# A change to a kernel

A Trainium2 kernel in Tile. Each change is traced through the code before it is run; then its result is given, and at the end why.

## The inputs

From the reference program:

~~~python
D_MODEL = 1024
BATCH = 1
SEQ = 1024
DEPTH = 1
PLE_DIM = 256
BRANCH_WIDTH = D_MODEL // 2
N_BRANCH = 3
FOX_HEAD_DIM = 64
FOX_HEADS = BRANCH_WIDTH // FOX_HEAD_DIM
FOX_WIDTH = FOX_HEADS * FOX_HEAD_DIM
FOX_BLOCK = 128
SC_WIDTH = BRANCH_WIDTH
SC_KERNEL = 3
DN_HEAD_DIM = 128
DN_HEADS = BRANCH_WIDTH // DN_HEAD_DIM
DN_WIDTH = DN_HEADS * DN_HEAD_DIM
DN_CONV = 4
DN_CHUNK = 64
D_FF = 128 * ((8 * D_MODEL // 3 + 127) // 128)
FFN_CONV = 3
EPS = 1e-6
IN_SIZES = (3 * FOX_WIDTH, FOX_HEADS, 3 * SC_WIDTH, 3 * DN_WIDTH, DN_HEADS, DN_HEADS, DN_WIDTH, N_BRANCH * D_MODEL)
IN_WIDTH = sum(IN_SIZES)
kernel_name = 'hybrid_fox_shortconv_gdn_parallel_block'
~~~

The reference program's inputs, by name, type and shape:

~~~text
x: float32 [1, 1024, 1024]
p: float32 [1, 1, 1024, 256]
g_mix: float32 [1, 1024]
w_in: float32 [1, 1024, 8208]
b_fox_f: float32 [1, 8]
fox_q_gain: float32 [1, 64]
fox_k_gain: float32 [1, 64]
sc_conv_w: float32 [1, 3, 512]
dn_conv_w: float32 [1, 4, 1536]
dn_a_log: float32 [1, 4]
dn_dt_bias: float32 [1, 4]
dn_norm_gain: float32 [1, 128]
w_branch: float32 [1, 3, 512, 1024]
w_o: float32 [1, 1024, 1024]
g_ffn: float32 [1, 1024]
w_up: float32 [1, 1024, 5632]
ffn_conv_w: float32 [1, 3, 5632]
w_down: float32 [1, 2816, 1024]
g_ple: float32 [1, 1024]
w_ple_gate: float32 [1, 1024, 1024]
w_ple: float32 [1, 256, 1024]
~~~

## The kernel

This version passes the check below. Parts that the changes do not touch are left out, as marked.

~~~python
from contextlib import ExitStack, contextmanager
import concourse.bass as bass
import concourse.tile as tile
from concourse import mybir
from concourse._compat import with_exitstack
F32 = mybir.dt.float32
F32R = mybir.dt.float32r
AF = mybir.ActivationFunctionType
ALU = mybir.AluOpType
AX = mybir.AxisListType
P = 128
T = 1024
D = 1024
KT = D // P
NF = 22
EPS = 1e-6
BIG = 1e30
LOG2E = 1.4426950408889634
LN2_HI, LN2_LO = 0.693145751953125, 1.4286068203094172e-6
ROUND = 1.5 * 2**23
# ... lines 21 to 26 stand in the diff
        "fox": [["", "", "", "s"],
                ["k", "gs", "", ""],
                ["", "", "", ""],
                ["", "v", "", ""],
                ["ks", "", "k", "k"],
                ["", "", "g", ""],
                ["", "", "", "s"],
                ["v", "s", "g", ""]]}
NB = (slice(0, 512), slice(512, 1024))
C_G1, C_G2, C_G3, C_QG, C_KG, C_SC, C_DN, C_NG, C_FF = 0, 8, 16, 24, 25, 26, 38, 86, 87
NCOL = C_FF + 132
U_FQ, U_FK, U_FV, U_SB, U_SC, U_SV, U_DN, U_Z, U_GT = 0, 4, 8, 12, 16, 20, 24, 36, 40
@with_exitstack
def hybrid_block(ctx: ExitStack, tc: tile.TileContext, I, out, dbg=None):
    nc = tc.nc
    dbg = dbg or {}
    V, S, G, Q = nc.vector, nc.scalar, nc.gpsimd, nc.sync
    uid = [0]
    def nm(s):
        uid[0] += 1
        return f"{s}_{uid[0]}"
    cp = ctx.enter_context(tc.tile_pool(name="cp", bufs=1))
    wp = ctx.enter_context(tc.tile_pool(name="wp", bufs=2))
    xp = ctx.enter_context(tc.tile_pool(name="xp", bufs=16))
    dr = ctx.enter_context(tc.tile_pool(name="dr", bufs=1, space=bass.MemoryType.DRAM))
    scopes, homes = [], {}
    @contextmanager
    def phase(name, psum=None, **roles):
        with ExitStack() as es:
            def pool(n, **k):
                return es.enter_context(tc.tile_pool(name=n, bufs=1, reuse_waits="tile", **k))
            sb = pool(name)
            ps = pool(name + "p", space=bass.MemoryType.PSUM) if psum else None
            old = dict(homes)
            homes.update({r: (sb, n) for r, n in roles.items()})
            homes.update({r: (ps, n) for r, n in (psum or {}).items()})
            scopes.append(sb)
            yield
            scopes.pop()
            homes.clear()
            homes.update(old)
    def pt(tag, bufs, w=512, dt=F32):
        pool, n = homes.setdefault(tag, (scopes[-1], bufs))
        return pool.tile([P, w], dt, tag=tag, name=nm(tag), bufs=n)
    def bank(role):
        pool, n = homes[role]
        return pool.tile([P, 512], F32, tag=role, name=nm(role), bufs=n)
    def mmb():
        return bank("mm")
    def smb():
        return bank("sm")
    def evb():
        return bank("ev")
    def tmp(role="tmp", dt=F32, w=512):
        return pt(role if role in homes else "tmp", 0, 516, dt)[:, 0:w]
    def small(n):
        return cp.tile([P, 8], F32, tag="small", name=nm("small"), bufs=24)[:, 0:n]
    def const(shape, dt, name):
        return cp.tile(shape, dt, tag=name, name=name)
    S.preload_act_table_set("natural_log_exp_and_others")
    cst = const([P, 7, P], F32, "cst")
    cols = const([P, NCOL], F32, "cols")
    rows = const([P, 16], F32, "rows")
    Q.dma_start(cols, I["cols"])
    ident, Uf, maskI, maskS, caus, bdf, off32 = (cst[:, i, :] for i in range(7))
    ones_r = const([P, P], F32R, "ones_r")
# ... lines 93 to 114 stand in the diff
            for j in range(kts):
                h, l = mov[j]
                wh, wl = w[(koff + j) // 4]
                sl = slice((koff + j) % 4 * P, (koff + j) % 4 * P + P)
                mm(ps, wh[:, sl], h[:, NB[nb]], j == 0, False)
# ... lines 120 to 125 stand in the diff
        if t is None:
            t = tmp("t") if w == 512 else small(w)
        S.activation(t, ps, AF.Ln, scale=scale)
        S.activation(y, t, AF.Exp, scale=-0.5)
        S.activation(t, y, AF.Square)
        V.scalar_tensor_tensor(out=t, in0=t, scalar=(0.5 if neg else -0.5) * scale, in1=ps, op0=ALU.mult, op1=ALU.mult)
        return t, y
    def newton(o, t, y, neg=False):
        V.scalar_tensor_tensor(out=o, in0=t, scalar=-1.5 if neg else 1.5, in1=y, op0=ALU.add, op1=ALU.mult)
    def norm_operand(kt, x, c):
        h, l = (xp.tile([P, T], F32R, tag="xg", name=nm("xg")) for _ in range(2))
        for nb in range(2):
            S.activation(h[:, NB[nb]], x[:, NB[nb]], AF.Copy, scale=col(c + kt))
            V.scalar_tensor_tensor(out=l[:, NB[nb]], in0=x[:, NB[nb]], scalar=col(c + kt),
                                   in1=h.bitcast(F32)[:, NB[nb]], op0=ALU.mult, op1=ALU.subtract)
        return h, l
    def sumsq(acc, x, first, eng=(G, G)):
        for nb in range(2):
            if first:
                S.activation(acc[nb], x[:, NB[nb]], AF.Square)
            else:
                sq = tmp("sq")
                S.activation(sq, x[:, NB[nb]], AF.Square)
                eng[nb].tensor_tensor(out=acc[nb], in0=acc[nb], in1=sq, op=ALU.add)
    def make_rstd(acc):
        r = cp.tile([P, T], F32, tag="rs", name=nm("rs"))
        for nb in range(2):
            h, l = tmp("h", F32R), tmp("l", F32R)
            S.activation(h, acc[nb], AF.Copy)
            V.scalar_tensor_tensor(out=l, in0=acc[nb], scalar=D * EPS / P, in1=h.bitcast(F32),
                                   op0=ALU.add, op1=ALU.subtract)
            ps = smb()
            mm(ps, ones_r, h, True, False)
            mm(ps, ones_r, l, False, True)
            newton(r[:, NB[nb]], *rsqrt(ps, 1.0 / D))
        return r
    ydr = [[dr.tile([P, T], F32, tag=f"y{b}{j}", name=f"y{b}{j}") for j in range(4)] for b in range(3)]
    ydn = dr.tile([P, 4, T], F32, tag="ydn", name="ydn")
    qdr = dr.tile([P, 4, T], F32, tag="qdr", name="qdr")
    kdr = dr.tile([P, 4, T], F32, tag="kdr", name="kdr")
# ... lines 166 to 171 stand in the diff
                                          ("beta", "eG", "eGt", "kdx", "nbe", "ssqq"))
    bd_r = const([P, P], F32R, "bd_r")
    U_r = const([P, P], F32R, "U_r")
    early = {}
    def first_norm():
        ones_f = pt("ones_f", 1, P)
        V.memset(ones_f, 1.0)
        V.tensor_copy(ones_r, ones_f)
        wsr, wsp = pt("wsr", 1, P), pt("wsp", 1, 256, F32R)
        pair = wsp.rearrange("p (k t c) -> p k t c", t=2, c=16)
        Q.dma_start(wsr, I["wsm"])
        S.activation(pair[:, :, 0], wsr.rearrange("p (k c) -> p k c", c=16), AF.Copy)
        V.tensor_tensor(out=pair[:, :, 1], in0=wsr.rearrange("p (k c) -> p k c", c=16),
                        in1=pair[:, :, 0].bitcast(F32), op=ALU.subtract)
        acc = [pt("acc", 2) for _ in range(2)]
        xr, xg = [pt("xr", 8, T) for _ in range(KT)], []
        for kt in range(KT):
            Q.dma_start(xr[kt], I["xT"][kt])
            xg.append(norm_operand(kt, xr[kt], C_G1))
            if kt == 1:
                early[U_FQ] = wload(I["win"][U_FQ])
        Q.dma_start(cst, I["cst"])
        Q.dma_start(rows, I["rows"])
# ... lines 195 to 197 left out
        for nb in range(2):
            for kt in range(KT):
                h, l = xg[kt]
                for n, x in ((32, h), (16, l)) if kt == 0 else ((16, l), (32, h)):
                    mm(few[nb][:n], wsp[:, kt * 32 : kt * 32 + n], x[:, NB[nb]], kt == 0 and n == 32,
                       kt == KT - 1 and n == 32)
        for kt in range(KT):
            sumsq(acc, xr[kt], kt == 0, (V, G))
        return xg, make_rstd(acc), few
    def exp32(x):
        n, r, k = (pt(t, 1, x.shape[-1]) for t in ("en", "er", "Yz"))
        k = k.bitcast(mybir.dt.int32)
        V.tensor_scalar(out=x, in0=x, scalar1=87.0, scalar2=-87.0, op0=ALU.min, op1=ALU.max)
        V.tensor_scalar(out=n, in0=x, scalar1=LOG2E, scalar2=ROUND, op0=ALU.mult, op1=ALU.add)
        V.tensor_scalar(out=n, in0=n, scalar1=-ROUND, scalar2=None, op0=ALU.add)
        V.tensor_scalar(out=k, in0=n, scalar1=127.0, scalar2=None, op0=ALU.add)
        V.tensor_scalar(out=k, in0=k, scalar1=23, scalar2=None, op0=ALU.logical_shift_left)
        V.scalar_tensor_tensor(out=r, in0=n, scalar=-LN2_HI, in1=x, op0=ALU.mult, op1=ALU.add)
        V.scalar_tensor_tensor(out=r, in0=n, scalar=-LN2_LO, in1=r, op0=ALU.mult, op1=ALU.add)
        V.tensor_scalar(out=x, in0=r, scalar1=1.0 / 5040, scalar2=None, op0=ALU.mult)
        for c in (720, 120, 24, 6, 2, 1):
            V.scalar_tensor_tensor(out=x, in0=x, scalar=1.0 / c, in1=r, op0=ALU.add, op1=ALU.mult)
        V.scalar_tensor_tensor(out=x, in0=x, scalar=1.0, in1=k.bitcast(F32), op0=ALU.add, op1=ALU.mult)
    def few_logits(few):
        sm32 = pt("sm32", 1, T)
        for nb, ps in enumerate(few):
            V.tensor_tensor(out=sm32[:32, NB[nb]], in0=ps[:32], in1=rs[:32, NB[nb]], op=ALU.mult)
# ... lines 225 to 230 left out
        V.tensor_tensor(out=smt, in0=smt, in1=both[:, :, 1], op=ALU.add)
        return smt
    def scalars(smt):
# ... lines 234 to 241 left out
        V.scalar_tensor_tensor(out=Y[:, :, 0:8], in0=smt[:, :, 0:8], scalar=-1.0,
                               in1=rows[:, 0:8].unsqueeze(1).to_broadcast([P, 8, 8]),
                               op0=ALU.mult, op1=ALU.subtract)
        V.tensor_tensor(out=Y[:, :, 8:12], in0=smt[:, :, 12:16],
                        in1=rows[:, 8:12].unsqueeze(1).to_broadcast([P, 8, 4]), op=ALU.add)
        V.scalar_tensor_tensor(out=Ye, in0=Y, scalar=-1.0, in1=Y, op0=ALU.mult, op1=ALU.min)
# ... lines 248 to 251 left out
        V.tensor_scalar(out=z, in0=e, scalar1=2.0, scalar2=None, op0=ALU.add)
        V.reciprocal(z, z)
        V.scalar_tensor_tensor(out=z, in0=z, scalar=2.0, in1=e, op0=ALU.mult, op1=ALU.mult)
        V.scalar_tensor_tensor(out=q, in0=z, scalar=0.25, in1=z, op0=ALU.mult, op1=ALU.mult)
        V.tensor_scalar(out=a, in0=q, scalar1=1.0 / 17, scalar2=None, op0=ALU.mult)
        for c in (15, 13, 11, 9, 7, 5, 3):
            V.scalar_tensor_tensor(out=a, in0=a, scalar=1.0 / c, in1=q, op0=ALU.add, op1=ALU.mult)
        V.scalar_tensor_tensor(out=a, in0=a, scalar=1.0, in1=z, op0=ALU.add, op1=ALU.mult)
        V.scalar_tensor_tensor(out=y[:, 0:96], in0=y[:, 0:96], scalar=0.0, in1=a, op0=ALU.max, op1=ALU.add)
        lf = flat("er")
        V.tensor_scalar(out=byc(lf)[:, 0:8, :], in0=Y[:, :, 0:8].rearrange("p t c -> p c t"), scalar1=-1.0,
                        scalar2=None, op0=ALU.mult)
        V.scalar_tensor_tensor(out=byc(lf)[:, 8:12, :], in0=Y[:, :, 8:12].rearrange("p t c -> p c t"), scalar=-1.0,
                               in1=ye[:, 96:100].unsqueeze(2).to_broadcast([P, 4, 8]), op0=ALU.mult, op1=ALU.mult)
        lfh, lfl = (pt(n, 1, 96, F32R) for n in ("lfh", "lfl"))
        split(lfh, lfl, lf[:, 0:96])
        V.tensor_scalar(out=beta, in0=smt[:, :, 8:12].rearrange("p t c -> p c t"), scalar1=-80.0, scalar2=None,
                        op0=ALU.max)
        S.activation(beta, beta, AF.Exp, scale=-1.0)
        S.activation(beta, beta, AF.Ln, bias=1.0)
        S.activation(beta, beta, AF.Exp, scale=-1.0)
        ptot, pg = smb(), smb()
        for m, o in ((ones_r, ptot), (U_r, pg)):
            mm(o[:, 0:96], m, lfh, True, False)
            mm(o[:, 0:96], m, lfl, False, True)
# ... lines 277 to 279 left out
        for t in range(7):
            V.tensor_tensor(out=cpre[:, 0:8, t + 1], in0=cpre[:, 0:8, t], in1=tot[:, 0:8, t], op=ALU.add)
        V.tensor_tensor(out=gall, in0=pg[:, 0:96].rearrange("p (c t) -> p c t", t=8), in1=cpre, op=ALU.add)
# ... lines 283 to 286 left out
        Q.dma_start(cdr.rearrange("c (t i) -> (c t) i", i=P), gt[:96])
        S.activation(eG, Gc, AF.Exp)
        S.activation(eGt, tot[:, 8:12, :], AF.Exp)
        V.tensor_tensor(out=kdx, in0=tot[:, 8:12, :], in1=Gc, op=ALU.subtract)
        S.activation(kdx, kdx, AF.Exp)
        V.scalar_tensor_tensor(out=nbe, in0=eG, scalar=-1.0, in1=beta, op0=ALU.mult, op1=ALU.mult)
    def sq_sum(x, m, eps, q):
        h, l = tmp("h", F32R), tmp("l", F32R)
        S.activation(h, x, AF.Square)
        G.tensor_tensor(out=q, in0=x, in1=x, op=ALU.mult)
        V.scalar_tensor_tensor(out=l, in0=q, scalar=eps, in1=h.bitcast(F32), op0=ALU.add, op1=ALU.subtract)
        ps = evb()
        mm(ps, m, h, True, False)
        mm(ps, m, l, False, True)
        return ps
    def conv_in(nb, prev, k):
        cv = tmp("cv", w=516)
        if nb == 0:
            G.memset(cv[:, 0 : k - 1], 0.0)
        else:
            G.tensor_copy(cv[:, 0 : k - 1], prev[:, 512 : 512 + k - 1])
        return cv
    def conv_out(cv, c0, k):
        o = tmp("o")
        S.activation(o, cv[:, 0:512], AF.Copy, scale=col(c0))
        for i in range(1, k):
            V.scalar_tensor_tensor(out=o, in0=cv[:, i : i + 512], scalar=col(c0 + i), in1=o,
                                   op0=ALU.mult, op1=ALU.add)
        return o
    def short_conv(j):
        hold = {}
        def ev_sc(nb, ps):
            t = pt("sc", 3)
            V.tensor_tensor(out=t, in0=ps, in1=rs[:, NB[nb]], op=ALU.mult)
            hold["c", nb] = t
        def ev_sv(nb, ps):
            cv = conv_in(nb, hold.get(("cv", 0)), 3)
            hold["cv", nb] = cv
            t = cv[:, 2:514]
            V.tensor_tensor(out=t, in0=ps, in1=rs[:, NB[nb]], op=ALU.mult)
            G.tensor_tensor(out=t, in0=t, in1=hold["c", nb], op=ALU.mult)
            o = conv_out(cv, C_SC + 3 * j, 3)
            y = hold["c", nb]
            G.tensor_tensor(out=y, in0=o, in1=rs[:, NB[nb]], op=ALU.mult)
            hold["y", nb] = y
        def ev_sb(nb, ps):
            y = hold["y", nb]
            V.tensor_tensor(out=y, in0=ps, in1=y, op=ALU.mult)
            Q.dma_start(ydr[1][j][:, NB[nb]], y)
        def run(kind):
            u, f = {"c": (U_SC, ev_sc), "v": (U_SV, ev_sv), "b": (U_SB, ev_sb)}[kind]
            dense(wload(I["win"][u + j]), KT, xg, f)
        return run
    def fox_proj(j):
        def st():
            return pt("st", 10, T, F32R)
        qs, kh, kl, vs = [], [], [], []
        def evac_qk(isq):
            def f(nb, ps):
                s = NB[nb]
                u = tmp("o")
                V.tensor_tensor(out=u, in0=ps, in1=rs[:, s], op=ALU.mult)
                q = tmp("sg")
                t, y = rsqrt(sq_sum(u, bd_r, EPS, q), 1.0 if isq else 1.0 / 64, neg=isq, t=q)
                G.tensor_tensor(out=u, in0=u, in1=y, op=ALU.mult)
                newton(u, t, u, neg=isq)
                g = col(C_QG if isq else C_KG)
                def low(o, i, hi):
                    V.scalar_tensor_tensor(out=o, in0=u[i], scalar=g[i], in1=hi.bitcast(F32)[i, s],
                                           op0=ALU.mult, op1=ALU.subtract)
                for e in range(2):
                    a, b = slice(64 * e, 64 * e + 64), slice(64 - 64 * e, 128 - 64 * e)
                    if isq:
                        S.activation(qs[e][a, s], u[a], AF.Copy, scale=g[a])
                        low(qs[e][b, s], a, qs[e])
                    else:
                        S.activation(kh[e][a, s], u[a], AF.Copy, scale=g[a])
                        S.activation(kh[e][b, s], u[a], AF.Copy, scale=g[a])
                        low(kl[e][a, s], a, kh[e])
                        S.activation(kl[e][b, s], kl[e].bitcast(F32)[a, s], AF.Copy)
# ... lines 367 to 390 left out
        for nb in range(2):
# ... lines 392 to 394 left out
    def softmax(e, b, cb, cd, qs, kh, kl, vs):
        pr = []
        for s in range(2):
            qt = 2 * b + s
            n = (qt + 1) * P
            sp, mn, sm = [], small(4), small(4)
# ... lines 401 to 432 left out
    def weigh(j, e, b, pr, vs):
        a, b_ = slice(64 * e, 64 * e + 64), slice(64 - 64 * e, 128 - 64 * e)
        py = bank("py")
        def values(i, w, h, l):
            last = i == b
# ... lines 438 to 460 left out
        V.tensor_tensor(out=yt[a, 0:256], in0=py[a, 0:256], in1=yt[a, 256:512], op=ALU.add)
# ... lines 462 to 473 left out
    gdr = {}
    def sigmoid(o):
        sg = tmp("sg")
        V.tensor_scalar(out=sg, in0=o, scalar1=-80.0, scalar2=None, op0=ALU.max)
        S.activation(sg, sg, AF.Exp, scale=-1.0)
        S.activation(sg, sg, AF.Ln, bias=1.0)
        S.activation(sg, sg, AF.Exp, scale=-1.0)
        return sg
    def silu(o):
        sg = sigmoid(o)
        G.tensor_tensor(out=o, in0=o, in1=sg, op=ALU.mult)
        return sg
    def gate_tile(b, dt):
# ... lines 487 to 490 left out
        gdr[b, dt] = dr.tile([P, T], F32, tag=f"g{b}{dt}", name=f"g{b}{dt}")
# ... lines 492 to 499 left out
    def dn_tile(kind, h):
        hold = {}
        ki = "qkv".index(kind)
        def f(nb, ps):
            cv = conv_in(nb, hold.get(0), 4)
# ... lines 505 to 507 left out
            sg = silu(o)
# ... lines 509 to 520 left out
        S.activation(e, e, AF.Exp, scale=sign)
        return gb, e
    def dn_solve():
        A, TT = (pt(n, 1, 4096).rearrange("p (x j) -> p x j", j=P) for n in ("A", "TT"))
        G.memset(TT, 0.0)
        for c in range(8):
            _, ee = decay(c, maskS, ALU.max, -1.0)
# ... lines 528 to 537 left out
        for b in range(4):
            p = slice(32 * b, 32 * b + 32)
# ... lines 540 to 543 left out
        for r in range(1, 32):
# ... lines 545 to 547 left out
            V.tensor_reduce(out=TL[:, r, 0:r], in_=pv, axis=AX.X, op=ALU.add, negate=True)
        for b in range(4):
            p = slice(32 * b, 32 * b + 32)
            V.transpose(out=TT[p, :, p].rearrange("p x c -> p c x"), in_=TL[p].rearrange("p r c -> p c r"))
        Ac, Tc = ([x[:, 4 * c : 4 * c + 4, :] for c in range(8)] for x in (A, TT))
        Xs, ws, w2s = [], {}, {}
        def to64(c):
            Xt = pt("X", 8)
            G.memset(Xt, 0.0)
            for b in range(4):
                p = slice(32 * b, 32 * b + 32)
                V.transpose(out=chunk(Xt)[p, :, p], in_=Tc[c][p, :, p])
            Xs.append(Xt)
            A1 = pt("A1", 1)
            G.tensor_tensor(out=chunk(A1), in0=Ac[c], in1=cbc(off32), op=ALU.mult)
            pw = smb()
            for h in range(4):
                mm(pw[:, hs(h)], A1[:, hs(h)], Xt[:, hs(h)], True, True)
            ws[c] = pt("sw", 2)
            S.activation(ws[c], pw, AF.Copy)
        def add64(c):
            px, pt_ = smb(), smb()
            for h in range(4):
                mm(px[:, hs(h)], Tc[c][:, h, :], ws[c][:, hs(h)], True, True)
            for h in range(4):
                mm(pt_[:, hs(h)], ws[c][:, hs(h)], Tc[c][:, h, :], True, True)
            V.tensor_tensor(out=Xs[c], in0=Xs[c], in1=px, op=ALU.subtract)
            V.tensor_tensor(out=Tc[c], in0=Tc[c], in1=chunk(pt_), op=ALU.subtract)
        def to128(c):
            p2 = smb()
            for h in range(4):
                mm(p2[0:64, h * 64 : h * 64 + 64], Ac[c][64:128, h, 0:64], chunk(Xs[c])[64:128, h, 64:128], True, True)
            w2s[c] = pt("w2", 2, 256)
            S.activation(w2s[c][0:64], p2[0:64, 0:256], AF.Copy)
        def add128(c):
            p3 = smb()
            for h in range(4):
                f = slice(h * 64, h * 64 + 64)
                mm(p3[0:64, f], Tc[c][0:64, h, 0:64], w2s[c][0:64, f], True, True)
            S.activation(chunk(Xs[c])[0:64, :, 64:128], p3[0:64, 0:256].rearrange("p (h c) -> p h c", c=64),
                         AF.Copy, scale=-1.0)
        for k in range(11):
            for i, f in enumerate((to64, add64, to128, add128)):
# ... lines 591 to 593 left out
    def dn_prep(c):
        kc, qc, vc = pt("ks", 2), pt("qc", 2), pt("vc", 2)
        for t, d in ((kc, kdr), (qc, qdr), (vc, vdr)):
            Q.dma_start(chunk(t), d[:, :, hs(c)])
        kdt, bv, pd, qe = (pt(t, 2) for t in ("kdt", "bv", "pd", "qe"))
# ... lines 599 to 601 left out
        V.tensor_tensor(out=chunk(kdt), in0=chunk(pk_), in1=bc(kdx, c), op=ALU.mult)
# ... lines 603 to 605 left out
        V.tensor_tensor(out=chunk(bv), in0=chunk(pv_), in1=bc(beta, c), op=ALU.mult)
        S.activation(qe, qc, AF.Square)
        pq_ = evb()
        for h in range(4):
            mm(pq_[:, h : h + 1], qe[:, hs(h)], Uf[:, 127:128], True, True)
# ... lines 611 to 613 left out
        G.tensor_tensor(out=qe, in0=qe, in1=qc, op=ALU.mult)
        ps = evb()
        for h in range(4):
            mm(ps[:, hs(h)], kc[:, hs(h)], qc[:, hs(h)], True, True)
        V.tensor_tensor(out=pd, in0=ps, in1=et, op=ALU.mult)
        return kc, kdt, bv, pd, qe
    def dn_state(c, Sst, X, kc, kdt, bv, pd, qe):
        w = bv
        if c:
            w = pt("w", 1)
            pa = smb()
            for h in range(4):
                mm(pa[:, hs(h)], kc[:, hs(h)], Sst[:, hs(h)], True, True)
            for h in range(4):
                V.scalar_tensor_tensor(out=w[:, hs(h)], in0=pa[:, hs(h)], scalar=nbe[:, h, c : c + 1],
                                       in1=bv[:, hs(h)], op0=ALU.mult, op1=ALU.add)
        pvn = smb()
        for h in range(4):
            mm(pvn[:, hs(h)], X[:, hs(h)], w[:, hs(h)], True, True)
        vn = pt("vn", 2)
        S.activation(vn, pvn, AF.Copy)
# ... lines 635 to 637 left out
        for h in range(4):
            mm(pst_[:, hs(h)], kdt[:, hs(h)], vn[:, hs(h)], True, True)
# ... lines 640 to 642 left out
        else:
            for h in range(4):
                V.scalar_tensor_tensor(out=Sn[:, hs(h)], in0=Sst[:, hs(h)], scalar=eGt[:, h, c : c + 1],
                                       in1=pst_[:, hs(h)], op0=ALU.mult, op1=ALU.add)
        return vn, Sn
    def dn_out(c, Sst, vn, pd, qe):
        po = bank("po")
        for h in range(4):
            if c:
                mm(po[:, hs(h)], qe[:, hs(h)], Sst[:, hs(h)], True, False)
            mm(po[:, hs(h)], pd[:, hs(h)], vn[:, hs(h)], c == 0, True)
        so, s2, ro = small(4), small(4), small(4)
        for h in range(4):
            S.activation(dump(), po[:, hs(h)], AF.Square, accum_out=so[:, h : h + 1])
        V.tensor_scalar(out=s2, in0=ssq_q[:, :, c], scalar1=EPS, scalar2=P * EPS, op0=ALU.add, op1=ALU.mult)
        V.scalar_tensor_tensor(out=so, in0=so, scalar=1.0 / P, in1=s2, op0=ALU.mult, op1=ALU.add)
        newton(ro, *rsqrt(so, 1.0))
        o = pt("on", 1)
        V.tensor_tensor(out=chunk(o), in0=chunk(po), in1=ro.unsqueeze(2).to_broadcast(eb), op=ALU.mult)
# ... lines 662 to 665 left out
        S.activation(yo, pot, AF.Copy, scale=col(C_NG))
        Q.dma_start(ydn[:, :, hs(c)], chunk(yo))
# ... lines 668 to 673 left out
    def mark():
        marks.append(pe[0].ins)
    def filler(kinds, back=LAG):
        for k in kinds:
            if spare.get(k):
                with tc.issue_after(marks[max(0, len(marks) - 1 - back)]):
                    spare[k].pop(0)()
    with phase("fx", psum=dict(mm=MM, ev=1), cv=3, o=3, sg=2, h=1, l=1, y=1, sc=3,
               smt=1, Y=1, ye=1, en=1, er=1, Yz=1, Yq=1, lfh=1, lfl=1):
        with phase("f0", psum=dict(sm=4), tmp=8):
            xg, rs, few = first_norm()
            smt = few_logits(few)
        with phase("f1", psum=dict(sm=SM1, py=1, pq=PQ)):
# ... lines 687 to 693 left out
            for j in range(4):
                for e in range(2):
                    hd = attention_head(j, e)
                    for b in range(4):
# ... lines 698 to 703 left out
                        if j < 3 and e == 0 and b == 3:
                            proj.append(fox_proj(j + 1))
# ... lines 706 to 710 left out
        with phase("f2", psum=dict(sm=SM2, po=1), X=8, et=2):
            filler("kkkk")
            mark()
            with phase("f2s"):
# ... lines 715 to 718 left out
            with phase("f2t"):
                preps = [dn_prep(0), dn_prep(1)]
                Ss, vns = [None], []
                for c in range(9):
                    if c < 8:
                        vn, Sn = dn_state(c, Ss[c], Xs[c], *preps[c])
                        vns.append(vn)
                        Ss.append(Sn)
                        mark()
                    if c:
                        dn_out(c - 1, Ss[c - 1], vns[c - 1], *preps[c - 1][3:])
                    if 2 <= c + 1 < 8:
                        preps.append(dn_prep(c + 1))
# ... lines 732 to 871 stand in the diff
            for j in range(4):
                Q.dma_start(o[j], ydn[:, j, :] if b == 2 else ydr[b][j])
def layout(inputs):
    import numpy as np
    a = {k: np.asarray(v) for k, v in inputs.items()}
    f32 = np.float32
    def units(w, kt):
        m = w.shape[1] // P
        return np.ascontiguousarray(w.reshape(kt, P, m, P).transpose(2, 1, 0, 3).reshape(m, P, kt * P))
    w_in = a["w_in"][0]
    big = [w_in[:, 0:1536], w_in[:, 1544:3080], w_in[:, 3080:4616], w_in[:, 4624:8208]]
    small = np.concatenate([w_in[:, 1536:1544], w_in[:, 4616:4624]], axis=1)
    o = {}
    o["xT"] = np.ascontiguousarray(a["x"][0].T.reshape(KT, P, T))
    o["pT"] = np.ascontiguousarray(a["p"][0, 0].T.reshape(2, P, T))
    o["win"] = np.concatenate([units(w, KT) for w in big], axis=0)
    o["wsm"] = np.ascontiguousarray(small.reshape(KT, P, 16).transpose(1, 0, 2).reshape(P, KT * 16))
    wb = a["w_branch"][0].reshape(3, 4, P, 4, 2, P)
    o["wbr"] = np.ascontiguousarray(wb.transpose(0, 3, 2, 4, 1, 5).reshape(12, P, 1024))
    o["wo"] = units(a["w_o"][0], KT)
    o["wup"] = units(a["w_up"][0], KT)
    wd = a["w_down"][0].reshape(NF, P, 4, 2, P)
    o["wdn"] = np.ascontiguousarray(np.concatenate(
        [wd[f0:f1].transpose(1, 2, 3, 0, 4).reshape(P, -1) for f0, f1 in GROUPS], axis=1))
    o["wpg"] = units(a["w_ple_gate"][0], KT)
    wp = a["w_ple"][0].reshape(2, P, 2, 4, P)
    o["wple"] = np.ascontiguousarray(wp.transpose(2, 1, 3, 0, 4).reshape(2, P, 1024))
    def cols(v):
        return v.reshape(-1, P).T
    def taps(w):
        k, c = w.shape
        return w.reshape(k, c // P, P).transpose(2, 1, 0).reshape(P, -1)
    o["cols"] = np.ascontiguousarray(np.concatenate([
        cols(a["g_mix"][0]), cols(a["g_ffn"][0]), cols(a["g_ple"][0]),
        cols(np.concatenate([a["fox_q_gain"][0]] * 2)), cols(np.concatenate([a["fox_k_gain"][0]] * 2)),
        taps(a["sc_conv_w"][0]), taps(a["dn_conv_w"][0]), cols(a["dn_norm_gain"][0]), taps(a["ffn_conv_w"][0]),
    ], axis=1))
    row = np.concatenate([a["b_fox_f"][0], a["dn_dt_bias"][0], a["dn_a_log"][0]])
    o["rows"] = np.ascontiguousarray(np.broadcast_to(row, (P, 16)))
    i, j = np.arange(P)[:, None], np.arange(P)[None, :]
    z = f32(0)
    o["cst"] = np.stack([
        (i == j).astype(f32), (i <= j).astype(f32),
        np.where(j >= i, f32(BIG), f32(-BIG)), np.where(j < i, f32(-BIG), f32(BIG)), np.where(j <= i, z, f32(BIG)),
        (i // 64 == j // 64).astype(f32),
        ((i // 64 == j // 64) & (i // 32 == j // 32 + 1)).astype(f32),
    ], axis=1).astype(f32)
    return o
def kernel(**inputs):
    import numpy as np
# ... lines 922 to 928 stand in the diff
        hybrid_block(tc, I, out)
    r = run_bass_kernel_spmd(nc, [arrays], core_ids=[0])
    got = np.asarray(r.results[0]["outT"])
    return np.ascontiguousarray(got.reshape(D, T).T).reshape(1, T, D)
~~~

## The check

Each version is built for the chip and then run in the instruction-level simulator with its race detector on. The run must end, and the outputs must be finite and agree with the reference within bounds. A version can fail by a data race, a semaphore race, a deadlock, NaN or inf, wrong values, a read of memory that it has not written, or a refusal by the build. The simulator fills memory that was never written with NaN and refuses most reads of bytes that still belong to an earlier tile. Tile gives a tile its slot at its first write; tiles of one tag take their slots in the order in which the code first writes them, while other ready work may be reordered; a deadlock over slots is found when the kernel is built. The race detector takes semaphore waits and drains, with what follows from them, as order. Queue order serves between TensorE's matmuls and transposes, except in the row-tile case below; on another engine it does not order a compute instruction's write after an earlier compute instruction's read, whatever the distance. It also counts as data races, when nothing orders them, two engines on one PSUM bank and 32-partition quadrant, reads included; two matmuls from different row tiles of one tiling mode into one bank and quadrant; and two Pool instructions in which different Q7 cores both read or both write the same 16 partitions, the cores being counted from each operand's start partition. A wait on an engine's compute instruction covers its earlier compute instructions. Most reads of SBUF or PSUM bytes last written under another tensor's name are refused, padding included.

## Change 1, to the kernel above

~~~diff
--- before.py
+++ after.py
@@ -21,6 +21,8 @@
 GROUPS = [(0, 4), (4, 8), (8, 12), (12, 16), (16, 19), (19, 22)]
 TC_ARGS = dict(schedule_with_timeline_sim=True)
 LAG, NDVE, WPOOL = 5, 1, 1
+WR, WO, SUMS, SUBS = 2, 5, "gvgv", "vvvvvvg"
+PLAIN = 2
 MM, PQ, SM1, SM2 = 2, 2, 2, 4
 PLAN = {"start": "kgs", "tail": "", "solve": "zzzzzvvvv",
         "steps": ["zs", "sz", "zs", "s", "s", "ks", "g", "sgs", "gs"],
@@ -93,22 +95,25 @@
     def col(i):
         return cols[:, i : i + 1]
     pe = [None]
-    def mm(o, l, r, start, stop):
-        pe[0] = nc.tensor.matmul(o, lhsT=l, rhs=r, start=start, stop=stop)
+    def mm(o, l, r, start, stop, more=False):
+        pe[0] = nc.tensor.matmul(o, lhsT=l, rhs=r, start=start, stop=stop, skip_group_check=more)
     def split(h, l, x, eng=None):
         S.activation(h, x, AF.Copy)
         (eng or V).tensor_tensor(out=l, in0=x, in1=h.bitcast(F32), op=ALU.subtract)
     weng = [G if WPOOL else V]
+    def wraw(src, n=1024):
+        wr = wp.tile([P, 1024], F32, tag="wr", name=nm("wr"), bufs=WR)
+        Q.dma_start(wr[:, :n], src)
+        return wr
+    def wsplit(x, eng):
+        m = x.shape[-1]
+        w = wp.tile([P, 1024], F32R, tag="wo", name=nm("wo"), bufs=WO)
+        h, l = w[:, 0:m], w[:, 512 : 512 + m]
+        split(h, l, x, eng)
+        return h, l
     def wload(src, n=1024, eng=None):
-        wr = wp.tile([P, 1024], F32, tag="wr", name=nm("wr"), bufs=2)
-        Q.dma_start(wr[:, :n], src)
-        parts = []
-        for c in range(0, n, 512):
-            m = min(512, n - c)
-            h, l = (wp.tile([P, 512], F32R, tag=t, name=nm(t), bufs=3) for t in ("wh", "wl"))
-            split(h[:, :m], l[:, :m], wr[:, c : c + m], eng or weng[0])
-            parts.append((h, l))
-        return parts
+        wr = wraw(src, n)
+        return [wsplit(wr[:, c : min(c + 512, n)], eng or weng[0]) for c in range(0, n, 512)]
     def dense(w, kts, mov, evac, koff=0):
         for nb in range(2):
             ps = mmb()
@@ -120,6 +125,79 @@
                 mm(ps, wh[:, sl], l[:, NB[nb]], False, False)
                 mm(ps, wl[:, sl], h[:, NB[nb]], False, j == kts - 1)
             evac(nb, ps)
+    def product(ps, w, xs, more=False):
+        wh, wl = w
+        for j, x in enumerate(xs):
+            sl = slice(j * P, j * P + P)
+            h, l = x[:, 0:512], x[:, 512:1024]
+            mm(ps, wh[:, sl], h, j == 0 and not more, False, more)
+            mm(ps, wh[:, sl], l, False, False, more)
+            mm(ps, wl[:, sl], h, False, j == len(xs) - 1, more)
+    def operand(x, new):
+        o = new()
+        split(o[:, 0:512], o[:, 512:1024], x)
+        return o
+    def moving_sums(b1, b2, new, eng):
+        x11, x12, x21, x22 = b1[:, NB[0]], b1[:, NB[1]], b2[:, NB[0]], b2[:, NB[1]]
+        t3, t2 = pt("u", 4), pt("u", 4)
+        for e, o, x, y in zip(eng, (t3, x12, t2, x21), (x22, x12, x22, x21), (x12, x11, x12, t2)):
+            (G if e == "g" else V).tensor_tensor(out=o, in0=x, in1=y, op=ALU.subtract)
+        return {6: operand(t2, new), 5: operand(x12, new), 7: operand(t3, new), 4: operand(x21, new)}
+    def wpair(src, n=1024):
+        w = pt("wq", 3, 1024)
+        Q.dma_start(w[:, :n], src)
+        return w
+    def stationary(a, b, m):
+        a11, a12, a21, a22 = a[:, 0:m], a[:, m : 2 * m], b[:, 0:m], b[:, m : 2 * m]
+        s1, s2, s3, s4 = (pt("ws", 3)[:, 0:m] for _ in range(4))
+        for e, o, x, y, op in zip(SUMS, (s1, s2, s3, s4), (a21, s1, a11, a12), (a22, a11, a21, s2), (ALU.add,) + (ALU.subtract,) * 3):
+            (G if e == "g" else V).tensor_tensor(out=o, in0=x, in1=y, op=op)
+        return {k: lambda x=x, e=e: wsplit(x, G if e == "g" else V)
+                for k, x, e in zip((1, 4, 2, 6, 3, 7, 5), (a11, a22, a12, s2, s4, s3, s1), SUBS)}
+    def seven(pairs, xs):
+        old = None
+        for new in [*pairs, None]:
+            if new:
+                w, (c11, c12, c21, c22), done = new()
+                a, b, c = mmb(), mmb(), mmb()
+                s1, u2, v = pt("u", 4), pt("u", 4), pt("u", 4)
+                product(a, w[1](), xs[1])
+                S.activation(s1, a, AF.Copy)
+            if old:
+                oa, ob, ou2, ow, o12, o21, odone = old
+                product(oa, ow[3](), xs[3], True)
+                S.activation(o12, oa, AF.Copy)
+            if new:
+                product(c, w[2](), xs[2])
+                V.tensor_tensor(out=c11, in0=c, in1=s1, op=ALU.add)
+            if old:
+                product(ob, ow[4](), xs[4], True)
+                V.tensor_tensor(out=o21, in0=ob, in1=ou2, op=ALU.add)
+                odone()
+            if new:
+                product(a, w[6](), xs[6], True)
+                S.activation(u2, a, AF.Copy)
+                product(b, w[7](), xs[7])
+                product(a, w[5](), xs[5], True)
+                S.activation(v, a, AF.Copy)
+                V.tensor_tensor(out=c22, in0=b, in1=v, op=ALU.add)
+                old = a, b, u2, w, c12, c21, done
+    def plain(ws, xs, outs):
+        ps = [mmb() for _ in range(4)]
+        ws = [w() for w in ws]
+        for k in range(8):
+            kt, half = k // 2, k % 2
+            for m in range(2):
+                wh, wl = ws[2 * m + half]
+                sl = slice(kt * P, kt * P + P)
+                for nb in range(2):
+                    x = xs[half, nb][kt]
+                    h, l, o = x[:, 0:512], x[:, 512:1024], ps[2 * m + nb]
+                    mm(o, wh[:, sl], h, k == 0, False)
+                    mm(o, wh[:, sl], l, False, False)
+                    mm(o, wl[:, sl], h, False, k == 7)
+        for o, p in zip(outs, ps):
+            S.activation(o, p, AF.Copy)
     def rsqrt(ps, scale, neg=False, t=None):
         w = ps.shape[-1]
         y = tmp("y") if w == 512 else small(w)
@@ -166,6 +244,8 @@
     zdr = dr.tile([P, 4, T], F32, tag="zdr", name="zdr")
     cdr = dr.tile([12, T], F32, tag="cdr", name="cdr")
     vdr = dr.tile([P, 4, T], F32, tag="vdr", name="vdr")
+    x2dr, pdr = ([dr.tile([P, T], F32, tag=f"{n}{k}", name=f"{n}{k}") for k in range(8)] for n in ("x2d", "pd"))
+    adr = [dr.tile([P, T], F32, tag=f"ad{f}", name=f"ad{f}") for f in range(NF)]
     gall = const([P, 12, 8], F32, "gall")
     Gc = gall[:, 8:12, :]
     beta, eG, eGt, kdx, nbe, ssq_q = (const([P, 4, 8], F32, n) for n in
@@ -732,140 +812,171 @@
                     filler(PLAN["steps"][c], 1)
                 filler("zzzz" + "s" * 12, 0)
     weng[0] = V
+    def xgt():
+        return xp.tile([P, T], F32R, tag="xg", name=nm("xg"))
     def big(dt=F32):
-        return pt("a", 19, T, dt)
-    with phase("me", psum=dict(mm=4, sm=2), tmp=10):
-        merged = [big() for _ in range(8)]
-        mh = []
-        for bi, b in enumerate((1, 0, 2)):
-            ys = []
-            for j in range(4):
-                yr, h, l = big(), big(F32R), big(F32R)
-                Q.dma_start(yr, ydr[b][j] if b < 2 else ydn[:, j, :])
-                if b == 2:
-                    zr = big()
-                    Q.dma_start(zr, zdr[:, j, :])
-                    G.tensor_tensor(out=yr, in0=yr, in1=zr, op=ALU.mult)
-                split(h, l, yr)
-                ys.append((h, l))
-            for d2 in range(4):
-                sgs = {}
-                for dt in (2 * d2, 2 * d2 + 1):
+        return pt("a", 16, T, dt)
+    with phase("la", psum=dict(mm=6, sm=2), a=16):
+        with phase("me", tmp=9, sg=4, yr=6):
+            def yr():
+                return pt("yr", 6, T)
+            for b in (1, 0, 2):
+                for dt in range(8):
                     if (b, dt) in gdr:
+                        continue
+                    gdr[b, dt] = dr.tile([P, T], F32, tag=f"g{b}{dt}", name=f"g{b}{dt}")
+                    def ev_g(nb, ps, b=b, dt=dt):
+                        g = tmp()
+                        V.tensor_tensor(out=g, in0=ps, in1=rs[:, NB[nb]], op=ALU.mult)
+                        S.activation(g, g, AF.Sigmoid)
+                        Q.dma_start(gdr[b, dt][:, NB[nb]], g)
+                    dense(wload(I["win"][U_GT + 8 * b + dt]), KT, xg, ev_g)
+            merged = [big() for _ in range(8)]
+            for bi, b in enumerate((1, 0, 2)):
+                ys = []
+                for j in range(4):
+                    y, h, l = yr(), xgt(), xgt()
+                    Q.dma_start(y, ydr[b][j] if b < 2 else ydn[:, j, :])
+                    if b == 2:
+                        zr = yr()
+                        Q.dma_start(zr, zdr[:, j, :])
+                        G.tensor_tensor(out=y, in0=y, in1=zr, op=ALU.mult)
+                    split(h, l, y)
+                    ys.append((h, l))
+                for d2 in range(4):
+                    sgs = {}
+                    for dt in (2 * d2, 2 * d2 + 1):
                         for nb in range(2):
                             sgs[dt, nb] = pt("sg", 4)
                             Q.dma_start(sgs[dt, nb], gdr[b, dt][:, NB[nb]])
-                        continue
-                    def ev_g(nb, ps, dt=dt):
-                        sg = pt("sg", 4)
-                        V.tensor_tensor(out=sg, in0=ps, in1=rs[:, NB[nb]], op=ALU.mult)
-                        S.activation(sg, sg, AF.Sigmoid)
-                        sgs[dt, nb] = sg
-                    dense(wload(I["win"][U_GT + 8 * b + dt]), KT, xg, ev_g)
-                w = wload(I["wbr"][4 * b + d2])
-                for dt in (2 * d2, 2 * d2 + 1):
-                    def ev_b(nb, ps, dt=dt):
-                        m = merged[dt][:, NB[nb]]
-                        if bi == 0:
-                            V.tensor_tensor(out=m, in0=ps, in1=sgs[dt, nb], op=ALU.mult)
-                            return
-                        t = sgs[dt, nb]
-                        V.tensor_tensor(out=t, in0=ps, in1=t, op=ALU.mult)
-                        G.tensor_tensor(out=m, in0=m, in1=t, op=ALU.add)
-                    dense(w, 4, ys, ev_b, koff=4 * (dt % 2))
-        for dt in range(8):
-            h = xp.tile([P, T], F32R, tag="xg", name=nm("xg"))
-            l = big(F32R)
-            for nb in range(2):
-                split(h[:, NB[nb]], l[:, NB[nb]], merged[dt][:, NB[nb]])
-            mh.append((h, l))
-        x2 = [big() for _ in range(8)]
-        acc = [tmp() for _ in range(2)]
-        xg2 = []
-        for dt in range(8):
-            Q.dma_start(x2[dt], I["xT"][dt])
-            def ev_o(nb, ps, dt=dt):
-                V.tensor_tensor(out=x2[dt][:, NB[nb]], in0=ps, in1=x2[dt][:, NB[nb]], op=ALU.add)
-            dense(wload(I["wo"][dt]), KT, mh, ev_o)
-            sumsq(acc, x2[dt], dt == 0)
-            xg2.append(norm_operand(dt, x2[dt], C_G2))
-        rs2 = make_rstd(acc)
-        acts = {}
-        def up(f):
-            hold = {}
-            def evac(half):
-                def g(nb, ps):
-                    cv = conv_in(nb, hold.get((half, 0)), 3)
-                    hold[half, nb] = cv
-                    V.tensor_tensor(out=cv[:, 2:514], in0=ps, in1=rs2[:, NB[nb]], op=ALU.mult)
-                    o = conv_out(cv, C_FF + 3 * (half * NF + f), 3)
-                    if half == 0:
-                        sg = pt("sg", 4)
-                        S.activation(sg, o, AF.Sigmoid)
-                        G.tensor_tensor(out=sg, in0=o, in1=sg, op=ALU.mult)
-                        hold["a", nb] = sg
-                    else:
-                        if nb == 0:
-                            acts[f] = big(F32R), big(F32R)
-                        V.tensor_tensor(out=o, in0=o, in1=hold["a", nb], op=ALU.mult)
-                        h, l = acts[f]
-                        split(h[:, NB[nb]], l[:, NB[nb]], o)
-                return g
-            dense(wload(I["wup"][f]), KT, xg2, evac(0))
-            dense(wload(I["wup"][NF + f]), KT, xg2, evac(1))
-        def down(f0, f1):
-            n = f1 - f0
-            for d2 in range(4):
-                c0 = f0 * 1024 + d2 * 256 * n
-                w = wload(I["wdn"][:, c0 : c0 + 256 * n], 256 * n)
-                for dt in (2 * d2, 2 * d2 + 1):
-                    def ev(nb, ps, dt=dt):
-                        V.tensor_tensor(out=x2[dt][:, NB[nb]], in0=ps, in1=x2[dt][:, NB[nb]], op=ALU.add)
-                    dense(w, n, [acts[f] for f in range(f0, f1)], ev, koff=n * (dt % 2))
-        for f0, f1 in GROUPS:
-            for f in range(f0, f1):
-                up(f)
-            down(f0, f1)
-        acc = [tmp() for _ in range(2)]
-        xg3 = []
-        for dt in range(8):
-            sumsq(acc, x2[dt], dt == 0)
-            xg3.append(norm_operand(dt, x2[dt], C_G3))
-        rs3 = make_rstd(acc)
-        ph = []
-        for k in range(2):
-            pr_, h, l = big(), big(F32R), big(F32R)
-            Q.dma_start(pr_, I["pT"][k])
-            split(h, l, pr_)
-            ph.append((h, l))
-        for dt in range(8):
-            if dt % 4 == 0:
-                wple = wload(I["wple"][dt // 4])
-            last = dt == 7
-            parts = {}
-            def finish(nb, g, other):
-                V.tensor_tensor(out=g, in0=other, in1=g, op=ALU.mult)
-                V.tensor_tensor(out=g, in0=g, in1=x2[dt][:, NB[nb]], op=ALU.add)
-                Q.dma_start(out[dt][:, NB[nb]], g)
-            def ev_p(nb, ps):
-                if last:
-                    return finish(nb, parts[nb], ps)
-                parts[nb] = pt("sg", 4)
-                S.activation(parts[nb], ps, AF.Copy)
-            def ev_f(nb, ps, dt=dt):
-                g = tmp()
-                V.tensor_tensor(out=g, in0=ps, in1=rs3[:, NB[nb]], op=ALU.mult)
-                S.activation(g, g, AF.Sigmoid)
-                if last:
-                    parts[nb] = g
-                else:
-                    finish(nb, g, parts[nb])
-            def ple():
+                    w = wload(I["wbr"][4 * b + d2])
+                    for dt in (2 * d2, 2 * d2 + 1):
+                        def ev_b(nb, ps, dt=dt):
+                            m = merged[dt][:, NB[nb]]
+                            if bi == 0:
+                                V.tensor_tensor(out=m, in0=ps, in1=sgs[dt, nb], op=ALU.mult)
+                                return
+                            t = sgs[dt, nb]
+                            V.tensor_tensor(out=t, in0=ps, in1=t, op=ALU.mult)
+                            G.tensor_tensor(out=m, in0=m, in1=t, op=ALU.add)
+                        dense(w, 4, ys, ev_b, koff=4 * (dt % 2))
+            mh = []
+            for dt in range(8):
+                h, l = big(F32R), xgt()
+                for nb in range(2):
+                    split(h[:, NB[nb]], l[:, NB[nb]], merged[dt][:, NB[nb]])
+                mh.append((h, l))
+            acc = [tmp() for _ in range(2)]
+            x2s = []
+            for dt in range(8):
+                x2 = big()
+                Q.dma_start(x2, I["xT"][dt])
+                def ev_o(nb, ps):
+                    V.tensor_tensor(out=x2[:, NB[nb]], in0=ps, in1=x2[:, NB[nb]], op=ALU.add)
+                dense(wload(I["wo"][dt]), KT, mh, ev_o)
+                sumsq(acc, x2, dt == 0, (V, G))
+                Q.dma_start(x2dr[dt], x2)
+                x2s.append(x2)
+            rs2 = make_rstd(acc)
+            ph = []
+            for k in range(2):
+                pr_, h, l = yr(), pt("yr", 6, T, F32R), pt("yr", 6, T, F32R)
+                Q.dma_start(pr_, I["pT"][k])
+                split(h, l, pr_)
+                ph.append((h, l))
+            for dt in range(8):
+                if dt % 4 == 0:
+                    wple = wload(I["wple"][dt // 4])
+                def ev_p(nb, ps, dt=dt):
+                    t = tmp()
+                    S.activation(t, ps, AF.Copy)
+                    Q.dma_start(pdr[dt][:, NB[nb]], t)
                 dense(wple, 2, ph, ev_p, koff=2 * (dt % 4))
-            def gate():
+        with phase("up"):
+            def taps(cv, c0):
+                o = pt("o", 3, T)
+                S.activation(o, cv[:, 0:T], AF.Copy, scale=col(c0))
+                for i in (1, 2):
+                    V.scalar_tensor_tensor(out=o, in0=cv[:, i : i + T], scalar=col(c0 + i), in1=o,
+                                           op0=ALU.mult, op1=ALU.add)
+                return o
+            def padded():
+                cs = pt("cg", 2, T + 4), pt("cw", 2, T + 4)
+                for c in cs:
+                    G.memset(c[:, 0:2], 0.0)
+                return cs
+            def spans(*cs):
+                return [c[:, 2 + 512 * nb : 514 + 512 * nb] for c in cs for nb in range(2)]
+            def gated(f, cg, cv):
+                o = taps(cg, C_FF + 3 * f)
+                sg = cg[:, 2 : T + 2]
+                S.activation(sg, o, AF.Sigmoid)
+                G.tensor_tensor(out=sg, in0=o, in1=sg, op=ALU.mult)
+                o = taps(cv, C_FF + 3 * (NF + f))
+                V.tensor_tensor(out=o, in0=o, in1=sg, op=ALU.mult)
+                Q.dma_start(adr[f], o)
+            def up(f):
+                w = stationary(wpair(I["wup"][f]), wpair(I["wup"][NF + f]), 512)
+                cg, cv = padded()
+                return w, spans(cg, cv), lambda: gated(f, cg, cv)
+            halves = {(h, nb): [] for h in range(2) for nb in range(2)}
+            for k in range(4):
+                for h in range(2):
+                    x = x2s[k + 4 * h]
+                    V.scalar_tensor_tensor(out=x, in0=x, scalar=col(C_G2 + k + 4 * h), in1=rs2, op0=ALU.mult, op1=ALU.mult)
+                    for nb in range(2):
+                        halves[h, nb].append(operand(x[:, NB[nb]], xgt))
+            xs = {1: halves[0, 0], 2: halves[1, 0], 3: halves[1, 1], 4: [], 5: [], 6: [], 7: []}
+            for f in range(PLAIN):
+                cg, cv = padded()
+                wa, wb = wpair(I["wup"][f]), wpair(I["wup"][NF + f])
+                plain([lambda x=x: wsplit(x, V) for x in (wa[:, 0:512], wa[:, 512:1024], wb[:, 0:512], wb[:, 512:1024])],
+                      halves, spans(cg, cv))
+                gated(f, cg, cv)
+                for k in (2 * f, 2 * f + 1):
+                    for i, t in moving_sums(x2s[k], x2s[k + 4], lambda: big(F32R), "vvvv").items():
+                        xs[i].append(t)
+            seven([lambda f=f: up(f) for f in range(PLAIN, NF)], xs)
+        with phase("do", tmp=8, sg=4):
+            acts = {}
+            def act(f):
+                r, h, l = pt("ar", 4, T), xgt(), xgt()
+                Q.dma_start(r, adr[f])
+                split(h, l, r)
+                acts[f] = h, l
+            x2 = [big() for _ in range(8)]
+            def down(f0, f1):
+                n = f1 - f0
+                for d2 in range(4):
+                    c0 = f0 * 1024 + d2 * 256 * n
+                    w = wload(I["wdn"][:, c0 : c0 + 256 * n], 256 * n)
+                    for dt in (2 * d2, 2 * d2 + 1):
+                        if f0 == 0:
+                            Q.dma_start(x2[dt], x2dr[dt])
+                        def ev(nb, ps, dt=dt):
+                            V.tensor_tensor(out=x2[dt][:, NB[nb]], in0=ps, in1=x2[dt][:, NB[nb]], op=ALU.add)
+                        dense(w, n, [acts[f] for f in range(f0, f1)], ev, koff=n * (dt % 2))
+            for f0, f1 in GROUPS:
+                for f in range(f0, f1):
+                    act(f)
+                down(f0, f1)
+            acc = [tmp() for _ in range(2)]
+            xg3 = []
+            for dt in range(8):
+                sumsq(acc, x2[dt], dt == 0)
+                xg3.append(norm_operand(dt, x2[dt], C_G3))
+            rs3 = make_rstd(acc)
+            for dt in range(8):
+                def ev_f(nb, ps, dt=dt):
+                    part = pt("sg", 4)
+                    Q.dma_start(part, pdr[dt][:, NB[nb]])
+                    g = tmp()
+                    V.tensor_tensor(out=g, in0=ps, in1=rs3[:, NB[nb]], op=ALU.mult)
+                    S.activation(g, g, AF.Sigmoid)
+                    V.tensor_tensor(out=g, in0=part, in1=g, op=ALU.mult)
+                    V.tensor_tensor(out=g, in0=g, in1=x2[dt][:, NB[nb]], op=ALU.add)
+                    Q.dma_start(out[dt][:, NB[nb]], g)
                 dense(wload(I["wpg"][dt]), KT, xg3, ev_f)
-            for part in (gate, ple) if last else (ple, gate):
-                part()
     for n, o in dbg.items():
         if n.startswith("y"):
             b = int(n[1])
@@ -922,7 +1033,7 @@
     import concourse.bacc as bacc
     from concourse.bass_utils import run_bass_kernel_spmd
     arrays = layout(inputs)
-    nc = bacc.Bacc("TRN2", target_bir_lowering=False, num_devices=1)
+    nc = bacc.Bacc("TRN2", target_bir_lowering=False, num_devices=1, dynamic_dma_scratch_size=1024)
     I = {n: nc.dram_tensor(n, a.shape, F32, kind="ExternalInput").ap() for n, a in arrays.items()}
     out = nc.dram_tensor("outT", (KT, P, T), F32, kind="ExternalOutput").ap()
     with tile.TileContext(nc, **TC_ARGS) as tc:
~~~

### Trace

1. The hunks, in order.
- Constants: `WR, WO = 2, 5`, `SUMS`, `SUBS`, `PLAIN = 2`.
- `mm` gains `skip_group_check`. `wload` is split into `wraw` and `wsplit`; tags `wh`/`wl` become one tag `wo`, 5 × [128,1024].
- New helpers: `product`, `operand`, `moving_sums` (tag `u`, 4), `wpair` (`wq`, 3), `stationary` (`ws`, 3), `seven` and `plain` (PSUM role `mm`).
- New DRAM tiles `x2dr`, `pdr`, `adr`.
- The tail becomes phase `la` (`mm=6, sm=2`, tag `a` 19 → 16) with subphases `me`, `up` (tags `o`, `cg`, `cw`) and `do` (`ar`).
- `dynamic_dma_scratch_size=1024`.

2. Does the narrower `wsplit` view break `dense`? For `down` with n = 3 the load is 768 wide, so the parts are 512 and 256 wide. `koff + j` reaches 5, giving part 1 and `sl` = 128:256, inside `w[:, 0:m]` with m = 256. `dense` holds 2 `wo` tiles and `plain` holds 4, against 5 slots.

3. Is the seven-product algebra right?
- `s1 = a21+a22`, `s2 = s1-a11`, `s3 = a11-a21`, `s4 = a12-s2`.
- `t3 = x22-x12`; then `x12` becomes T1 = x12-x11; `t2 = x22-T1`; `x21` becomes x21-t2 = -T4.
- The keys pair 1:(a11,B11), 2:(a12,B21), 3:(s4,B22), 4:(a22,-T4), 5:(s1,T1), 6:(s2,t2), 7:(s3,t3).
- `c11 = P1+P2`, `u2 = P1+P6`, `v = u2+P5`, `c22 = P7+v`, `o12 = v+P3`, `o21 = P7-a22·T4+u2`.
- `spans(cg, cv)` gives cg nb0, cg nb1, cv nb0, cv nb1, which matches c11, c12, c21, c22.

Folding `rs2` into `x` before the matmul is linear per column. The values agree with the plain product.

4. Does accumulation after a read of bank `a` hold? `product(a, w[6](), xs[6], True)` has no start flag. The Trainium skill, "PSUM — Partial Sum Buffer", says that `last_mm` leaves the written-bits set, that a matmul without `first_mm` adds where the bit is set, and that a synchronised read in mid-group is allowed. It warns of another group's `first_mm` in the same bank, but `b` and `c` are separate live tiles in their own banks. Tile orders `S.activation(s1, a, ...)` against the next matmul through tile `a`. Banks: 6 + 2 = 8; at most `oa`, `ob`, `a`, `c` and then `b` are live.

5. Space, in bytes per partition, during `up`.
- `cp`, printed tiles: 3584 + 896 + 64 + 512 + 768 + 4096 + 384 + 768 + 1024 = 12096.
- `wp`: 7 × 4096 = 28672. `xp`: 65536. `a`: 65536.
- `up`: `u` 8192, `wq` 12288, `ws` 6144, `o` 12288, `cg`/`cw` 4 × 4128 = 16512; together 55424.

The total is 227264. The Trainium skill, "SBUF — State Buffer", gives 224 KiB active, 229376 bytes; less the 1024 scratch this is 228352. The margin is about 1,000 bytes on the printed lines; constants in omitted lines are not counted. `me` (about 51500) and `do` (about 41200) are smaller.

6. Small tags in `seven`. `ws` has 3 slots for 4 sums: `s4` needs the slot of `s3` or `s1`. `s3` is freed by the split for `w[7]`, which follows the splits for keys 1, 2, 6, none of which reads `s4`. The old `s4` is freed by `ow[3]()`, which follows only `w[1]()`. For `wq`, the second tile of the next pair takes the slot of the old `a`, whose readers lie in its own trip. `u` holds `ou2`, `s1`, `u2`, `v`: at most 4. No cycle arises among these.

7. Tag `xg`, 16 slots. All gates are now computed first, so the 16 `xg` tiles are freed before `ys`. `ys` 8 + `mh` low halves 8 = 16. `halves` takes 16 after the `wo` products. In `do`, `acts` needs at most 8 per group, then `xg3` 16. Each fits.

8. Tag `a`, 16 slots, in `me`: `merged` 8 + `mh` high halves 8 = 16; each `x2` takes a slot that a split `merged[dt]` frees. After the last `wo` product only `x2s[0..7]` remain: 8 live.

9. Tag `a` in `up`. `moving_sums(x2s[k], x2s[k+4], lambda: big(F32R), ...)` writes four new tiles in the order `6: operand(t2)`, `5: operand(x12)`, `7: operand(t3)`, `4: operand(x21)`. `x2s[k]` is last read by `operand(x12)`, and `x2s[k+4]` by `operand(x21)`. The operands are read by every trip of `seven` up to f = 21.
- k = 0: 8 → 9, 10, free `x2s[0]` 9, 10, 11, free `x2s[4]` 10.
- k = 1: 10 → peak 13 → 12.
- k = 2: 12 → peak 15 → 14.
- k = 3: 14 → 15 (`t2`), 16 (`x12`), free `x2s[3]` 15, 16 (`t3`). `operand(x21)` now asks for a slot.

The holders are 15 operand tiles and `x2s[7]`. `x2s[7]` is freed only after `split(o[:, 0:512], o[:, 512:1024], x)` of this same operand has read it. Had key 7 come last, the count would close at 16, but tiles of one tag are first written in code order, so `t3` takes the slot first.

10. Can one of the 15 operands be freed without `xs[4][3]`? The earliest last read is `product(a, w[6](), xs[6], True)` at f = 21. Trip f = 3 issues `product(ob, ow[4](), xs[4], True)`, which reads `xs[4][3]`. `o21` of f = 2 depends on it, and `gated(2, cg, cv)` reads `o21` inside `cv`. `cw` has 2 slots, held by f = 2 and f = 3, so `padded()` for f = 4 gets none; `wq` stalls likewise, since the tile holding `a22` and the `wo` tile for key 4 are not passed on indefinitely, and `ob` keeps its bank. Trip 21 is never reached. The cycle runs: slot of `a` → `xs[4][3]` → `o21` of f = 2 → `cw` slot → later trips → release of an operand → slot of `a`. It holds on every schedule.

11. Remaining places. `x2dr[dt]` is stored before the in-place scaling of `x`, and Tile orders the write after that read. `adr[f]` is written for all 22 f by `gated`; `pdr` and `gdr` are written in both halves before their loads. `rs` has one slot: `rs2` follows the last gate, `rs3` follows the scaling. The pads `c[:, 0:2]` are set and `taps` reads up to column T+2. All printed DMAs go through `Q`, so the smaller scratch is unused by them. GpSimd touches only SBUF tiles.

12. Weighing. The slot shortage of steps 9 and 10 is certain from the printed lines and is met when the kernel is built. A space refusal is possible only if omitted constants exceed the margin of about 1,000 bytes of step 5. The algebra and PSUM use give no fault. The build is expected to stop with a deadlock over the slots of tag `a`, at `operand(x21, new)` for k = 3.

Verdict before the run: it deadlocks (chance of passing: 7 in 100).

### Result

The version deadlocked.

~~~text
DeadlockException: Deadlock detected!
Tile wr_2663_14490 (needed by I-14491, InstDMACopy from kernel.py::106) is waiting for a slot of tag 'wr' of pool 'wp' (bufs=2); all of that tag's slots are held by wr_2649_14358, wr_2656_14424.
Tile a_2168_11399 (needed by I-11400, InstActivation from kernel.py::101) is waiting for a slot of tag 'a' of pool 'la' (bufs=16); all of that tag's slots are held by a_2038_10712, a_2133_11200, a_2134_11203, a_2135_11206, a_2136_11209, a_2139_11218, a_2140_11221, a_2141_11224, a_2142_11227, a_2159_11372, a_2160_11375, a_2161_11378, a_2162_11381, a_2165_11390, a_2166_11393, a_2167_11396.
Tile cw_2218_11663 (needed by I-11665, InstMemset from kernel.py::906) is waiting for a slot of tag 'cw' of pool 'up' (bufs=2); all of that tag's slots are held by cw_2176_11415, cw_2195_11517.
Tile cg_2217_11662 (needed by I-11664, InstMemset from kernel.py::906) is waiting for a slot of tag 'cg' of pool 'up' (bufs=2); all of that tag's slots are held by cg_2175_11414, cg_2194_11516.
Tile ws_2239_11803 (needed by I-11807, InstTensorTensor from kernel.py::154) is waiting for a slot of tag 'ws' of pool 'up' (bufs=3); all of that tag's slots are held by ws_2236_11800, ws_2237_11801, ws_2238_11802.
Tile u_2224_11671 (needed by I-11794, InstActivation from kernel.py::182) is waiting for a slot of tag 'u' of pool 'up' (bufs=4); all of that tag's slots are held by u_2181_11422, u_2200_11524, u_2222_11669, u_2223_11670.
Tile mm_2244_11814 (needed by I-11853, InstMatmult from kernel.py::99) is waiting for a slot of tag 'mm' of pool 'lap' (bufs=6); all of that tag's slots are held by mm_2178_11419, mm_2197_11521, mm_2219_11666, mm_2220_11667, mm_2221_11668, mm_2242_11812.
Tile wo_2254_11894 (needed by I-11895, InstActivation from kernel.py::101) is waiting for a slot of tag 'wo' of pool 'wp' (bufs=5); all of that tag's slots are held by wo_2205_11574, wo_2228_11720, wo_2249_11834, wo_2250_11850, wo_2251_11866.
[cut]
~~~

## Why change 1 failed

Another version passed the same check. Against the failing version:

~~~diff
--- before.py
+++ after.py
@@ -139,10 +139,10 @@
         return o
     def moving_sums(b1, b2, new, eng):
         x11, x12, x21, x22 = b1[:, NB[0]], b1[:, NB[1]], b2[:, NB[0]], b2[:, NB[1]]
-        t3, t2 = pt("u", 4), pt("u", 4)
-        for e, o, x, y in zip(eng, (t3, x12, t2, x21), (x22, x12, x22, x21), (x12, x11, x12, t2)):
+        t3, t2, t4 = (pt("u", 4) for _ in range(3))
+        for e, o, x, y in zip(eng, (t3, x12, t2, t4), (x22, x12, x22, x21), (x12, x11, x12, t2)):
             (G if e == "g" else V).tensor_tensor(out=o, in0=x, in1=y, op=ALU.subtract)
-        return {6: operand(t2, new), 5: operand(x12, new), 7: operand(t3, new), 4: operand(x21, new)}
+        return {6: operand(t2, new), 5: operand(x12, new), 7: operand(t3, new), 4: operand(t4, new)}
     def wpair(src, n=1024):
         w = pt("wq", 3, 1024)
         Q.dma_start(w[:, :n], src)
@@ -900,6 +900,7 @@
                     V.scalar_tensor_tensor(out=o, in0=cv[:, i : i + T], scalar=col(c0 + i), in1=o,
                                            op0=ALU.mult, op1=ALU.add)
                 return o
+            stored = []
             def padded():
                 cs = pt("cg", 2, T + 4), pt("cw", 2, T + 4)
                 for c in cs:
@@ -914,7 +915,7 @@
                 G.tensor_tensor(out=sg, in0=o, in1=sg, op=ALU.mult)
                 o = taps(cv, C_FF + 3 * (NF + f))
                 V.tensor_tensor(out=o, in0=o, in1=sg, op=ALU.mult)
-                Q.dma_start(adr[f], o)
+                stored.append(Q.dma_start(adr[f], o).ins)
             def up(f):
                 w = stationary(wpair(I["wup"][f]), wpair(I["wup"][NF + f]), 512)
                 cg, cv = padded()
@@ -952,7 +953,8 @@
                     w = wload(I["wdn"][:, c0 : c0 + 256 * n], 256 * n)
                     for dt in (2 * d2, 2 * d2 + 1):
                         if f0 == 0:
-                            Q.dma_start(x2[dt], x2dr[dt])
+                            with tc.issue_after(stored[-1]):
+                                Q.dma_start(x2[dt], x2dr[dt])
                         def ev(nb, ps, dt=dt):
                             V.tensor_tensor(out=x2[dt][:, NB[nb]], in0=ps, in1=x2[dt][:, NB[nb]], op=ALU.add)
                         dense(w, n, [acts[f] for f in range(f0, f1)], ev, koff=n * (dt % 2))
~~~

The sixteen slots of tag `a` run out in `moving_sums`. Phase `up` begins with the eight `x2s` tiles. Each call adds four operand tiles, read until the last trip of `seven`, and frees two: 8, 10, 12, 14 before k = 3. Then key 6 makes 15, key 5 makes 16 and frees `x2s[3]`, and key 7 makes 16. Last, `4: operand(x21, new)` needs a slot while still reading `x21` inside `x2s[7]`.

The message matches: `a_2168_11399` waits on fifteen names in runs of 4, 4, 4 and 3, plus `a_2038_10712`, which is `x2s[7]`: the printed lines make 94 `nm` calls between that tile and the first operand, `a_2133_11200`. No operand is freed either: `product(ob, ow[4](), xs[4], True)` needs the missing tile, so `gated` for f = 2 cannot finish, and `cw`, `cg`, `u`, `mm`, `wo`, `ws` and `wr` back up.

The deciding rule is Tile's, as the check states it: a slot is given at the first write, and one tag's tiles are first written in code order. The counts come from the code. These lines are new; the earlier kernel had no such operands.

The repair writes the fourth difference into `t4`, tag `u`, so that subtraction is the last read of `x2s[7]`. For k = 3: 14, 13, 14, 15, 14, 15, 16. This cures the cycle; that hunk alone is not run. The passing version also queues the `x2[dt]` reloads in `do` behind the last `adr` store with `tc.issue_after(stored[-1])`, which does not alter this count.

On a chip. The build stops while the instructions are being ordered, so no program exists and nothing reaches a chip.

The trace in hindsight. Step 9 decided it, counting fifteen operands plus `x2s[7]` at `operand(x21, new)`; step 10 closed the cycle, and the message shows `cw_2176_11415` and `cw_2195_11517` holding both `cw` slots.

Step 5 rested on left-out constants; its 227264 bytes recount, and the passing version, with the same pools, settles that the space fits. That version keeps `seven`, so the algebra of step 3 and the continued accumulation of step 4 pass the check. The remark in step 9 that key 7 written last would close at 16 recounts but is not run.

To carry over. When a result is computed in place in a tile and then copied into a new tile of the same tag, count that tag's live tiles at each first write in code order, on the last trip above all: the source keeps its slot until the copy has read it.
